# A change to a kernel

A Trainium2 kernel in Tile. Each change is traced through the code before it is run; then its result is given, and at the end why.

## The inputs

From the reference program:

~~~python
D_MODEL = 1024
BATCH = 1
SEQ = 1024
DEPTH = 1
GRID_W = 64
CTX_LEN = 256
H_A = 8
KV_A = 2
G_A = H_A // KV_A
DH_A = 64
WINDOW = 128
BLOCK = 128
BAND = BLOCK + 2 * WINDOW
H_B = 8
NOPE_B = 64
ROPE_B = 32
V_B = 64
Q_RANK = 384
KV_RANK = 256
MLA_SCALE = (NOPE_B + ROPE_B) ** -0.5
W_QA = H_A * DH_A
W_KA = KV_A * DH_A
W_VA = KV_A * DH_A
IN_WIDTHS = (W_QA, W_KA, W_VA, Q_RANK, KV_RANK, ROPE_B)
IN_DIM = sum(IN_WIDTHS)
SPLIT_POINTS = tuple(int(v) for v in np.cumsum(IN_WIDTHS)[:-1])
MIX_DIM = H_A * DH_A + H_B * V_B
N_EXPERTS = 16
CAP_FACTOR = 2
D_FF = 512
ROPE_BASE = 10000.0
EPS = 1e-6
kernel_name = "hybrid_swa_mla_ec_moe_dit"
_drawn_inputs = setup_inputs
def setup_inputs(seed: int = 0) -> dict:
    key = jax.random.key(seed)
    ks = jax.random.split(key, 20)
    f32 = jnp.float32
    L = DEPTH
    def nrm(k, shape, scale):
        return jax.random.normal(k, shape, f32) * scale
    return {
        "x": nrm(ks[0], (BATCH, SEQ, D_MODEL), 1.0),
        "c": nrm(ks[1], (BATCH, D_MODEL), 1.0),
        "ctx": nrm(ks[2], (BATCH, CTX_LEN, D_MODEL), 1.0),
        "c_ctx": nrm(ks[3], (D_MODEL,), 1.0),
        "w_mod": nrm(ks[4], (L, D_MODEL, 6 * D_MODEL), 0.5 * D_MODEL ** -0.5),
        "b_mod": nrm(ks[5], (L, 6 * D_MODEL), 0.01),
        "norm_attn": 1.0 + nrm(ks[6], (L, D_MODEL), 0.02),
        "norm_ffn": 1.0 + nrm(ks[7], (L, D_MODEL), 0.02),
        "w_in": nrm(ks[8], (L, D_MODEL, IN_DIM), D_MODEL ** -0.5),
        "sink": nrm(ks[9], (L, H_A), 0.5),
        "q_norm": 1.0 + nrm(ks[10], (L, Q_RANK), 0.02),
        "kv_norm": 1.0 + nrm(ks[11], (L, KV_RANK), 0.02),
        "w_q_up": nrm(ks[12], (L, Q_RANK, H_B * (NOPE_B + ROPE_B)), Q_RANK ** -0.5),
        "w_kv_up": nrm(ks[13], (L, KV_RANK, H_B * (NOPE_B + V_B)), KV_RANK ** -0.5),
        "w_out": nrm(ks[14], (L, MIX_DIM, D_MODEL), MIX_DIM ** -0.5),
        "w_router": nrm(ks[15], (L, D_MODEL, N_EXPERTS), D_MODEL ** -0.5),
        "w_gate": nrm(ks[16], (L, N_EXPERTS, D_MODEL, D_FF), D_MODEL ** -0.5),
        "w_up": nrm(ks[17], (L, N_EXPERTS, D_MODEL, D_FF), D_MODEL ** -0.5),
        "w_down": nrm(ks[18], (L, N_EXPERTS, D_FF, D_MODEL), D_FF ** -0.5),
        "norm_final": 1.0 + nrm(ks[19], (D_MODEL,), 0.02),
    }
def setup_inputs(seed=0):
    import zlib
    import numpy as np
    out = dict(_drawn_inputs(seed))
    spreads = {}
    factors = {'ctx': 3.433,
     'b_mod': 8.0,
     'norm_attn': 8.0,
     'norm_ffn': 8.0,
     'sink': 8.0,
     'q_norm': 8.0,
     'kv_norm': 8.0,
     'w_q_up': 3.516,
     'norm_final': 2.836}
    for name, (base, spread) in spreads.items():
        noise = np.random.default_rng([zlib.crc32(name.encode()), seed]).standard_normal(out[name].shape)
        drawn = base * np.exp(spread * noise) if base else spread * noise
        out[name] = __import__('jax').numpy.asarray(drawn.astype(out[name].dtype))
    for name, factor in factors.items():
        out[name] = (out[name] * factor).astype(out[name].dtype)
    return out
~~~

## The kernel

This version passes the check below. Parts that the changes do not touch are left out, as marked.

~~~python
from contextlib import ExitStack
import numpy as np
import concourse.bass as bass
import concourse.tile as tile
from concourse import mybir
from concourse._compat import with_exitstack
from concourse.masks import make_identity
F32 = mybir.dt.float32
F32R = mybir.dt.float32r
BF = mybir.dt.bfloat16
I32 = mybir.dt.int32
AF = mybir.ActivationFunctionType
OP = mybir.AluOpType
# ... lines 14 to 16 left out
D = 1024
S = 1024
CL = 256
NT = 8
NCT = 2
NK = NT + NCT
WIN = 1440
HA = 8
HB = 8
SC_A = 0.125
# ... lines 27 to 29 left out
DFF = 512
EPS = 1e-6
NEG = -1e30
def f32(ap):
    return ap.bitcast(F32)
# ... lines 35 to 37 left out
def tile_backbone(ctx: ExitStack, tc, x, c, ctxt, c_ctx, w_mod, b_mod, norm_attn, norm_ffn, w_in,
# ... lines 39 to 47 left out
    class Pool:
        def __init__(self, name, side="left", space=None):
            kw = dict(name=name, bufs=1, side=side, reuse_waits="tile")
            if space is not None:
                kw["space"] = space
            self.g = tc.tile_pool(**kw)
            self.p = self.g.__enter__()
        def tile(self, shape, dt, name, bufs=1, tag=None):
            return self.p.tile(shape, dt, name=name, tag=tag or name, bufs=bufs)
        def close(self):
            self.g.__exit__(None, None, None)
# ... lines 59 to 62 left out
    def copy(eng, o, i, scale=None):
        if eng is act:
            if scale is None:
                act.activation(o, i, AF.Copy)
            else:
                act.activation(o, i, AF.Copy, scale=scale)
# ... lines 69 to 73 left out
    dram = Pool("dram", space=DRAM)
# ... lines 75 to 77 left out
    rcd = dram.tile([HA + HB, S], F32, "rcd")
    mrd = dram.tile([1, 2 * D], F32, "mrd")
    modd = dram.tile([4, D], F32, "modd")
    con = Pool("con")
# ... lines 82 to 92 left out
    sinkb = con.tile([128, HA], F32, "sinkb")
    nc.sync.dma_start(out=sinkb, in_=row(sink, 0, HA, 128))
    sink8 = con.tile([128, HA], F32, "sink8")
    ones = con.tile([128, 128], F32, "ones")
    dve.memset(ones, 1.0)
    neghalf = con.tile([128, 1], F32, "neghalf")
    pool.memset(neghalf, -0.5)
    def rstd_of(p, ss, n):
        r = p.tile([128, 1], F32, "rstd", bufs=4)
        pool.tensor_scalar(r, ss, 1.0 / n, EPS, op0=OP.mult, op1=OP.add)
        pool.tensor_tensor(out=r, in0=r, in1=neghalf, op=OP.pow)
        return r
    p1b = Pool("p1b")
# ... lines 106 to 111 stand in the diff
    ra = p1c.tile([128, NT, 128], F32, "ra")
    qa = p1a.tile([128, NT, 512], F32, "qa")
    ka = p1a.tile([128, NK, 128], F32, "ka")
    va = p1a.tile([128, NK, 128], F32, "va")
    mq = p1a.tile([128, 3, 128], F32, "mq")
    mlr = p1a.tile([128, 2, 128], BF, "mlr")
    ph1 = Pool("ph1")
    shb = ph1.tile([128, D], F32, "shb")
    scb = ph1.tile([128, D], F32, "scb")
    ph1b = Pool("ph1b")
    wmp = Pool("wmp", side="right")
    psa = Pool("psa", space=PSUM)
    def bank(tag, shape=(128, 512)):
        return psa.tile(list(shape), F32, tag, bufs={"s": 3, "x": 2, "m": 3}[tag])
# ... lines 126 to 128 left out
    pst = bank("m", (128, 21))
# ... lines 130 to 132 left out
    act.activation(csv, vc[:, 0:16], AF.Exp, scale=-1.0)
    dve.tensor_scalar(csv, csv, 1.0, None, op0=OP.add)
# ... lines 135 to 145 left out
    psm = [bank(t, (4, 512)) for t in ("s", "s", "s", "x")]
# ... lines 147 to 154 left out
    for k in range(8):
        wmh = wmp.tile([128, 2 * D], F32R, "wmh", bufs=2)
        wml = wmp.tile([128, 2 * D], F32R, "wml", bufs=2)
        for q in range(2):
            wm = ph1b.tile([128, D], F32, "wm", bufs=4, tag="big")
            nc.sync.dma_start(out=wm, in_=wmr[k * 128:(k + 1) * 128, q * D:(q + 1) * D])
            sl = slice(q * D, (q + 1) * D)
            split(act, dve, wmh[:, sl], wml[:, sl], wm)
            for w_ in (wmh, wml):
                for n in (2 * q, 2 * q + 1):
                    pe.matmul(psm[n], c4v[:, :, k], w_[:, n * 512:(n + 1) * 512], start=False,
                              stop=(k == 7 and w_ is wml))
# ... lines 167 to 169 left out
    def mod_finish():
        for n in (2, 3, 0, 1):
            copy((act, dve)[n % 2], mr[:, n * 512:(n + 1) * 512], psm[n])
        for o in (D, 0):
            for n in range(2):
                pb = bank("m")
                pe.matmul(pb, sel[:, 0:1].to_broadcast([4, 128]),
                          mr[:, o + n * 512:o + (n + 1) * 512], start=True, stop=True)
                sl = slice(n * 512, (n + 1) * 512)
                if o:
                    dve.scalar_tensor_tensor(scb[:, sl], pb, 1.0, scb[:, sl], op0=OP.add, op1=OP.mult)
# ... lines 181 to 184 left out
    def stats(t):
        xt = xts[t]
        ss = ph1b.tile([128, 1], F32, "ss", bufs=2)
        hb = ph1b.tile([128, 2, 8, 128], F32R, "hb", bufs=2)
        act.activation(hb[:, 0].rearrange("p a b -> p (a b)"), xt, AF.Square, accum_out=ss)
        rst[t] = (rstd_of(ph1b, ss, D), hb)
    def front(t, fast=False):
        if t == NT:
            nab = ph1b.tile([128, D], F32, "nab", bufs=4, tag="big")
            nc.sync.dma_start(out=nab, in_=row(norm_attn, 0, D, 128))
            nc.sync.dma_start(out=scb, in_=mrd[0:1, D:].to_broadcast([128, D]))
            nc.sync.dma_start(out=shb, in_=mrd[0:1, 0:D].to_broadcast([128, D]))
            dve.scalar_tensor_tensor(scb, scb, 1.0, nab, op0=OP.add, op1=OP.mult)
        if t not in rst:
            stats(t)
        xt = xts.pop(t)
        r, hb = rst.pop(t)
# ... lines 202 to 204 left out
    def trans(t):
        h, hh, hl = hT[t]
        for b in range(2):
            pt = bank("m").rearrange("p (a b) -> p a b", a=4)
# ... lines 209 to 211 left out
            split(act, dve, hh[:, 4 * b:4 * b + 4], hl[:, 4 * b:4 * b + 4], pt)
    def rope(dst, src, tab, w, nh, eng):
        n = w // 4
        t1 = ph1b.tile([128, 512], F32, "rt1")[:, :nh * w]
        t2 = ph1b.tile([128, 512], F32, "rt2")[:, :nh * w]
        s3 = src
        v = lambda a: a.rearrange("p (h w) -> p h w", w=w)
        dve.tensor_mul(v(t1), s3, tab[:, None, 0:w].to_broadcast([128, nh, w]))
# ... lines 220 to 223 left out
        for cc in range(2):
            dve.tensor_mul(t5[:, :, :, cc], s5[:, :, :, 1 - cc],
                           sn[:, None, :, cc].to_broadcast([128, nh, 2, n]))
        eng.tensor_add(dst, v(t1), v(t2))
    def proj(ts, hook=None):
        pss = []
        for t in ts:
            lat = t < NT
            groups = [(0, 512), (512, 512), (1024, 416)] if lat else [(512, 256), (1152, 288)]
            pss.append((groups, [bank(g) for g in (("s", "s", "s") if t % 2 == 0 else ("x", "x", "m"))[:len(groups)]]))
        for k in range(8):
            if hook is not None:
                hook(k)
            for t, (groups, ps) in zip(ts, pss):
                h, hh, hl = hT[t]
                for m, (st, mv) in enumerate(((hh, wih), (hh, wil), (hl, wih))):
                    for (o, n), p in zip(groups, ps):
                        pe.matmul(p[:, :n], st[:, k], mv[k][:, o:o + n], start=(k == 0 and m == 0),
                                  stop=(k == 7 and m == 2))
# ... lines 243 to 257 stand in the diff
            pool.tensor_add(ss[:, 3:4], ss[:, 1:2], ss[:, 2:3])
            rq = rstd_of(ph1b, ss[:, 3:4], 384)
            rope(qa[:, t].rearrange("p (h w) -> p h w", w=64),
                 ps[0].rearrange("p (h w) -> p h w", w=64), ra[:, t], 64, 8, pool)
            rope(ka[:, kt].rearrange("p (h w) -> p h w", w=64),
                 pk[:, 0:128].rearrange("p (h w) -> p h w", w=64), ra[:, t], 64, 2, pool)
            rope(kr[:, kt].rearrange("p (h w) -> p h w", w=32),
                 pz[:, 384:416].rearrange("p (h w) -> p h w", w=32), rb[:, t], 32, 1, dve)
            act.activation(cq[:, t, 0:256], pk[:, 256:512], AF.Copy, scale=rq)
            act.activation(cq[:, t, 256:384], pz[:, 0:128], AF.Copy, scale=rq)
        else:
            act.activation(ka[:, kt], pk[:, 0:128], AF.Copy)
            act.activation(kr[:, kt], pz[:, 256:288], AF.Copy)
        act.activation(ckv[:, kt], pz[:, o:o + 256], AF.Copy, scale=rk)
# ... lines 272 to 274 left out
    def win_load(i):
        k, q = divmod(i, 2)
        wst_[i] = ph1b.tile([128, D], F32, "wst", bufs=4, tag="big")[:, :HW]
        nc.sync.dma_start(out=wst_[i], in_=winr[k * 128:(k + 1) * 128, q * HW:(q + 1) * HW])
    def win_split(k):
        h_ = phw.tile([128, WIN], F32R, f"wih{k}")
        l_ = phw.tile([128, WIN], F32R, f"wil{k}")
        for q in range(2):
            sl = slice(q * HW, (q + 1) * HW)
            split(act, pool if k % 2 and q else dve, h_[:, sl], l_[:, sl], wst_.pop(2 * k + q))
        wih.append(h_)
        wil.append(l_)
    def late_consts():
        pool.memset(mq, 0.0)
        pool.affine_select(out=mq[:, 0], in_=mq[:, 0], pattern=[[1, 128]], compare_op=OP.is_ge, fill=NEG,
                           base=0, channel_multiplier=-1)
        pool.affine_select(out=mq[:, 2], in_=mq[:, 2], pattern=[[-1, 128]], compare_op=OP.is_ge, fill=NEG,
                           base=0, channel_multiplier=1)
        dve.tensor_copy(mlr[:, 0], mq[:, 2])
        dve.tensor_copy(mlr[:, 1], mq[:, 0])
        dve.tensor_scalar(sink8, sinkb, 1.0 / SC_A, None, op0=OP.mult)
# ... lines 296 to 301 left out
    phw = Pool("phw", side="right")
# ... lines 303 to 324 left out
    for o in (0, D):
        for n in range(2):
            pb = bank("m", (1, 512))
            pe.matmul(pb, sel[:, 1:2], mr[:, o + n * 512:o + (n + 1) * 512], start=True, stop=True)
            act.activation(mr[0:1, o + n * 512:o + (n + 1) * 512], pb, AF.Copy)
    nc.sync.dma_start(out=mrd, in_=mr[0:1, :])
    front(2)
    trans(2)
    evac(0, ps01[0])
    front(3)
    late_consts()
    for t in range(2, NK):
        ps = proj((t,), lambda k, t=t: trans(t + 1) if k == 5 and t + 1 < NK else None)[0]
        if t == 2:
            evac(1, ps01[1])
# ... lines 340 to 373 stand in the diff
            r = pl.tile([64, S], F32, "rbc", bufs=1)[:, c0:c1]
            nc.sync.dma_start(out=r, in_=rcd[hh:hh + 1, c0:c1].to_broadcast([64, c1 - c0]))
            st["r"] = r
        def s2():
            for hf in halves:
                o = 512 * hf
                pool.tensor_mul(ou[0:64, o:o + 512], ou[0:64, o:o + 512], st["r"][:, o - c0:o - c0 + 512])
                nc.sync.dma_start(out=mixd[hf][hh * 64:(hh + 1) * 64, :], in_=ou[0:64, o:o + 512])
        return list(zip(delay, (s0, s1, s2)))
    class Runner:
        def __init__(self):
            self.at = {}
            self.u = 0
        def add(self, u, f):
            self.at.setdefault(u, []).append(f)
        def run(self, units, emit_s, emit_pv, la):
            n = len(units)
            st = {}
            for u in range(n + la):
                self.u = u
                for f in self.at.pop(u, []):
                    f()
                if u < n:
                    st[u] = emit_s(u, units[u])
                if u >= la:
                    emit_pv(u - la, units[u - la], st.pop(u - la))
# ... lines 400 to 404 left out
    def softmax_parts(pl, ps, n, scale):
        pf = pl.tile([128, 512], F32, "pf", bufs=PB[0])
        ph = pl.tile([128, 512], F32R, "ph", bufs=PB[1])
        lo = pl.tile([128, 512], F32R, "pl", bufs=PB[1])
        act.activation(ph[:, :n], ps[:, :n], AF.Exp, scale=scale)
        act.activation(pf[:, :n], ps[:, :n], AF.Exp, scale=scale)
        return pf, ph, lo
    kst = [pk.tile([128, NK * 128], F32R, f"ks{g}") for g in range(2)]
    k1t = [pk.tile([65, NK * 128], F32R, f"k1{g}") for g in range(2)]
    vah = pk.tile([128, NK, 2, 130], F32R, "vah")
    vas = va.rearrange("p t (g d) -> p t g d", g=2)
    def va_prep(t0, t1):
        dve.tensor_copy(vah[:, t0:t1, :, 0:64], vas[:, t0:t1])
        pool.tensor_sub(vah[:, t0:t1, :, 66:130], vas[:, t0:t1], f32(vah[:, t0:t1, :, 0:64]))
    def ka_prep(t0, t1):
        n = (t1 - t0) * 128
        pt = bank("m")
        for t in range(t0, t1):
            pe.transpose(pt[:, (t - t0) * 128:(t - t0 + 1) * 128], ka[:, t], ident)
        sl = slice(t0 * 128, t1 * 128)
        act.activation(kst[0][0:64, sl], pt[0:64, :n], AF.Copy)
        dve.tensor_sub(kst[0][64:128, sl], pt[0:64, :n], f32(kst[0][0:64, sl]))
        act.activation(kst[1][64:128, sl], pt[64:128, :n], AF.Copy)
        dve.tensor_copy(kst[1][0:64, sl], f32(kst[1][64:128, sl]))
# ... lines 429 to 435 stand in the diff
        steps = []
        q2, ql, mx, nm = {}, {}, {}, {}
        def alloc():
            for h in hs:
                q2[h] = pk.tile([128, S], F32R, "q2", bufs=4)
                ql[h] = pk.tile([65, S], F32R, "ql", bufs=4)
                QA[h] = (q2[h], ql[h])
                mx[h] = pk.tile([128, 8, 2], F32, "mx", bufs=4)
            nm["v"] = pk.tile([128, 16], F32, "nm", bufs=2)
        steps.append(alloc)
        def tr(b):
            pt = bank("m")
            for j in range(4):
                pe.transpose(pt[:, j * 128:(j + 1) * 128],
                             qa[:, 4 * b + j, pair * 128:(pair + 1) * 128], ident)
            sl = slice(b * 512, (b + 1) * 512)
            a, bb = hs
            act.activation(q2[a][0:64, sl], pt[0:64], AF.Copy)
            act.activation(q2[a][64:128, sl], pt[0:64], AF.Copy)
            dve.tensor_sub(ql[a][0:64, sl], pt[0:64], f32(q2[a][0:64, sl]))
# ... lines 456 to 462 stand in the diff
                pe.matmul(pm[:, j], q2[h][0:64, (t + j) * 128:(t + j + 1) * 128], kst[g][0:64, 0:256],
                          start=True, stop=True)
            dve.tensor_reduce(out=mx[h][:, t:t + 2, 0], in_=pm, axis=AX.X, op=OP.max)
        def mxb(h, t):
            j0, j1 = max(t - 1, 0), min(t + 2, NT)
            n = (j1 - j0) * 128
            pm = bank("m")
            pe.matmul(pm[:, :n], q2[h][0:64, t * 128:(t + 1) * 128],
                      kst[g][0:64, (NCT + j0) * 128:(NCT + j1) * 128], start=True, stop=True)
            junk = pk.tile([128, 384], F32, "mjunk")
            mo = j0 - (t - 1)
            dve.tensor_tensor_reduce(out=junk[:, :n], in0=pm[:, :n],
                                     in1=mq[:, mo:mo + (j1 - j0)].rearrange("p a b -> p (a b)"),
                                     scale=1.0, scalar=-3e38, op0=OP.add, op1=OP.max,
                                     accum_out=mx[h][:, t, 1:2])
        for h in hs:
            for t in range(0, NT, 2):
                steps.append(lambda h=h, t=t: (mxc(h, t), mxb(h, t)))
                steps.append(lambda h=h, t=t: mxb(h, t + 1))
        def fin():
            for i, h in enumerate(hs):
                v = nm["v"][:, 8 * i:8 * i + 8]
                dve.tensor_max(v, mx[h][:, :, 0], mx[h][:, :, 1])
                dve.tensor_scalar(v, v, sink8[:, h:h + 1], -1.0, op0=OP.max, op1=OP.mult)
        def fin2():
            pt = bank("m")
            pe.transpose(pt[:16, :128], nm["v"], ident)
            rr = pk.tile([16, 128], F32R, "rr", bufs=2)
# ... lines 491 to 497 stand in the diff
        for hf in range(2):
            lst = [(0, 512 * hf, 512 * hf + 512, None)]
            for j in range(NT):
                b0, b1 = max(j - 1, 4 * hf), min(j + 1, 4 * hf + 3)
                if b0 <= b1:
                    lst.append((NCT + j, b0 * 128, (b1 + 1) * 128, j))
            lst.append((1, 512 * hf, 512 * hf + 512, None))
            for i, (kc, q0, q1, j) in enumerate(lst):
                units.append((h, hf, kc, q0, q1, j, i == 0, i == len(lst) - 1))
    R = Runner()
    per_pair = len(units) // 4
    wqh = ph2.tile([128, 3, 768], F32R, "wqh")
    wql = ph2.tile([128, 3, 768], F32R, "wql")
    cqh = ph2.tile([128, 3, S], F32R, "cqh")
    cql = ph2.tile([128, 3, S], F32R, "cql")
# ... lines 513 to 519 stand in the diff
        act.activation(cqh[:, k, sl], pt, AF.Copy, scale=vc[:, 16 + k:17 + k])
        dve.scalar_tensor_tensor(cql[:, k, sl], pt, vc[:, 16 + k:17 + k], f32(cqh[:, k, sl]),
                                 op0=OP.mult, op1=OP.subtract)
    def q_up(t, g):
        pq = bank("s")
        for k in range(3):
            for m, (st, mv) in enumerate(((cqh, wqh), (cqh, wql), (cql, wqh))):
                pe.matmul(pq[:, :384], st[:, k, t * 128:(t + 1) * 128], mv[:, k, g * 384:(g + 1) * 384],
                          start=(k == 0 and m == 0), stop=(k == 2 and m == 2))
        s3 = pq[:, :384].rearrange("p (h w) -> p h w", w=96)
        d3 = qb[:, t, g * 384:(g + 1) * 384].rearrange("p (h w) -> p h w", w=96)
        act.activation(d3[:, :, 0:64], s3[:, :, 0:64], AF.Copy)
        t1 = ph2.tile([128, 4, 32], F32, "t1", bufs=2)
        t2 = ph2.tile([128, 4, 32], F32, "t2", bufs=2)
        dve.tensor_mul(t1, s3[:, :, 64:96], rb[:, t, None, 0:32].to_broadcast([128, 4, 32]))
        v5 = lambda a: a.rearrange("p h (a c n) -> p h a c n", a=2, c=2)
        sn = rb[:, t, 32:64].rearrange("p (a c n) -> p a c n", a=2, c=2)
        for cc in range(2):
# ... lines 538 to 566 stand in the diff
    macc = [mac.tile([128, D], F32, f"macc{j}") for j in range(4)]
    for j in range(4):
        pool.memset(macc[j], 0.0)
        nc.sync.dma_start(out=macc[j][0:1, :], in_=row(b_mod, (2 + j) * D, D, 1))
    pend = []
    def mod_acc():
# ... lines 573 to 589 stand in the diff
        h, hf, kc, q0, q1, j, first, last = un
        g = h // 4
        q2, ql = QA[h]
        n = q1 - q0
        ps = bank("s")
        ks = slice(kc * 128, (kc + 1) * 128)
        masks = []
        if j is not None:
            for m, b in ((0, j + 1), (1, j - 1)):
                if q0 <= b * 128 < q1:
                    masks.append((m, b * 128 - q0))
        pe.matmul(ps[:, :n], kst[g][:, ks], q2[:, q0:q1], start=True, stop=False)
        pe.matmul(ps[:, :n], k1t[g][:, ks], ql[:, q0:q1], start=False, stop=not masks)
        for i, (m, o) in enumerate(masks):
            pe.matmul(ps[:, o:o + 128], identb, mlr[:, m], start=False, stop=i == len(masks) - 1)
        pf, ph, lo = softmax_parts(pa, ps, n, SC_A)
        (dve if u % 2 else pool).tensor_sub(lo[:, :n], pf[:, :n], f32(ph[:, :n]))
        return ph, lo
    def pv_a(u, un, pp):
        h, hf, kc, q0, q1, j, first, last = un
        g = h // 4
        ph, lo = pp
        n = q1 - q0
        if first:
            xo[h, hf] = bank("x", (65, 512))
        xx = xo[h, hf]
        o = q0 - 512 * hf
        pe.matmul(xx[:, o:o + n], vah[:, kc, g, 0:65], ph[:, :n], start=first, stop=False)
        pe.matmul(xx[0:64, o:o + n], vah[:, kc, g, 66:130], ph[:, :n], start=False, stop=False)
        pe.matmul(xx[:, o:o + n], vah[:, kc, g, 0:65], lo[:, :n], start=False, stop=last)
        if last:
            if hf == 0:
# ... lines 622 to 632 stand in the diff
            pb = bank("m", (1, 512))
            pe.matmul(pb, ones[:, 0:1], macc[j][:, n * 512:(n + 1) * 512], start=True, stop=True)
            act.activation(macc[j][0:1, n * 512:(n + 1) * 512], pb, AF.Copy)
        nc.sync.dma_start(out=modd[j:j + 1, :], in_=macc[j][0:1, :])
    pa.close()
    mac.close()
    pk.close()
    p1a.close()
    wms = Pool("wms", side="right")
    pbk = Pool("pbk", side="right")
    kn = pbk.tile([128, 4, NK * 128], F32, "kn")
    vb = pbk.tile([128, NK, 512], F32, "vb")
    khs = [pbk.tile([97, NK * 128], F32R, f"kh{i}") for i in range(2)]
    kls = [pbk.tile([96, NK * 128], F32R, f"kl{i}") for i in range(2)]
    pbq = Pool("pbq", side="right")
    ph2 = Pool("ph2b")
    wkv = wms.tile([128, 2, D], F32, "wst0")
    nc.sync.dma_start(out=wkv, in_=w_kv_up.rearrange("l (k p) e -> p (l k) e", p=128))
    cvh = ph2.tile([128, 2, NK * 128], F32R, "cvh")
    cvl = ph2.tile([128, 2, NK * 128], F32R, "cvl")
    wkh = ph2.tile([128, 2, 512], F32R, "wkh")
    wkl = ph2.tile([128, 2, 512], F32R, "wkl")
    wvh = ph2.tile([128, 2, 512], F32R, "wvh")
    wvl = ph2.tile([128, 2, 512], F32R, "wvl")
    TG = ((0, 4), (4, 8), (8, 10))
    def ckv_trans(t0, t1, k):
        n = (t1 - t0) * 128
        sl = slice(t0 * 128, t1 * 128)
        pt = bank("m")
        for t in range(t0, t1):
            pe.transpose(pt[:, (t - t0) * 128:(t - t0 + 1) * 128], ckv[:, t, k * 128:(k + 1) * 128], ident)
        act.activation(cvh[:, k, sl], pt[:, :n], AF.Copy, scale=vc[:, 19 + k:20 + k])
        dve.scalar_tensor_tensor(cvl[:, k, sl], pt[:, :n], vc[:, 19 + k:20 + k], f32(cvh[:, k, sl]),
                                 op0=OP.mult, op1=OP.subtract)
    def kr_trans(t0, t1):
        n = (t1 - t0) * 128
        sl = slice(t0 * 128, t1 * 128)
        pt = bank("s")
# ... lines 671 to 676 left out
    def kn_mm(pr, t0, t1):
        n = (t1 - t0) * 128
        sl = slice(t0 * 128, t1 * 128)
        pt = bank("s")
        for k in range(2):
            for m, (st, mv) in enumerate(((wkh, cvh), (wkl, cvh), (wkh, cvl))):
                pe.matmul(pt[:, :n], st[:, k, pr * 128:(pr + 1) * 128], mv[:, k, sl],
                          start=(k == 0 and m == 0), stop=(k == 1 and m == 2))
        act.activation(kn[:, pr, sl], pt[:, :n], AF.Copy)
    def v_mm(t):
        pt = bank("x")
        for k in range(2):
            for m, (st, mv) in enumerate(((cvh, wvh), (cvh, wvl), (cvl, wvh))):
                pe.matmul(pt, st[:, k, t * 128:(t + 1) * 128], mv[:, k], start=(k == 0 and m == 0),
# ... lines 691 to 703 left out
    for q in range(2):
        dve.tensor_copy(khs[q][96:97, :], ones[0:1, 0:1].to_broadcast([1, NK * 128]))
    vh = [pbq.tile([128, NK, 130], F32R, f"vh{i}") for i in range(2)]
    for i in range(2):
        dve.tensor_copy(vh[i][:, :, 64], ones[:, 0:NK])
    QB = {}
    def prep_b(h):
        st = {}
        kh, kl, vv = khs[h % 2], kls[h % 2], vh[h % 2]
        steps = []
        def kprep():
# ... lines 715 to 718 left out
            else:
                scr = pbq.tile([128, NK * 128], F32R, "scr")
# ... lines 721 to 727 left out
        def alloc():
            st["q"] = pbq.tile([97, S], F32R, "qh", bufs=2)
            st["l"] = pbq.tile([96, S], F32R, "ql", bufs=2)
            QB[h] = (st["q"], st["l"], kh, kl, vv)
            st["m"] = pbq.tile([128, 8, 3], F32, "mx", bufs=2)
        def tr(b):
            pt = bank("m")
            for j in range(4):
                pe.transpose(pt[:96, j * 128:(j + 1) * 128], qb[:, 4 * b + j, h * 96:(h + 1) * 96], ident)
            sl = slice(b * 512, (b + 1) * 512)
            act.activation(st["q"][0:96, sl], pt[:96], AF.Copy)
            dve.tensor_sub(st["l"][:, sl], pt[:96], f32(st["q"][0:96, sl]))
        def mxp(t, j):
            pm = bank("m")
            pe.matmul(pm, st["q"][0:96, t * 128:(t + 1) * 128], kh[0:96, j * 512:(j + 1) * 512],
                      start=True, stop=True)
            dve.tensor_reduce(out=st["m"][:, t, j:j + 1], in_=pm, axis=AX.X, op=OP.max)
        def mxq(t):
            pm = bank("m").rearrange("p (a b) -> p a b", a=2)
            for j in range(2):
                pe.matmul(pm[:, j], st["q"][0:96, (t + j) * 128:(t + j + 1) * 128], kh[0:96, 1024:1280],
                          start=True, stop=True)
            dve.tensor_reduce(out=st["m"][:, t:t + 2, 2], in_=pm, axis=AX.X, op=OP.max)
        def fin():
            nm = pbq.tile([128, 8], F32, "nm", bufs=2)
            dve.tensor_reduce(out=nm, in_=st["m"], axis=AX.X, op=OP.max)
            dve.tensor_scalar(nm, nm, -1.0, None, op0=OP.mult)
            st["nm"] = nm
        def fin2():
            nm = st["nm"]
            pt = bank("m")
            pe.transpose(pt[:8, :128], nm, ident)
            rr = pbq.tile([8, 128], F32R, "rr", bufs=2)
            act.activation(rr, pt[:8, :128], AF.Copy)
            pool.dma_start(out=st["q"][96:97, :], in_=rr)
        steps += [kprep, alloc, lambda: tr(0), lambda: tr(1), vprep]
        for t in range(0, NT, 2):
            for tt in (t, t + 1):
                for j in range(2):
                    steps.append(lambda t=tt, j=j: mxp(t, j))
            steps.append(lambda t=t: mxq(t))
        steps += [fin, lambda: None, fin2]
        return steps
    units = [(h, hf, kc, kc == 0, kc == NK - 1) for h in range(HB) for hf in range(2) for kc in range(NK)]
    per = 2 * NK
    sb = prep_b(0)
    fill = [lambda t=t: v_mm(t) for t in range(NK)]
    fill += [lambda pr=pr, g=g: kn_mm(pr, *g) for pr in range(1, 4) for g in TG]
    fill.append(kr_copy)
    vp = sb.pop(4)
    for f in sb[:4]:
        f()
        fill.pop(0)()
    sb = sb[4:]
    while sb or fill:
        if fill:
            fill.pop(0)()
        if sb:
            sb.pop(0)()
    vp()
    ph2.close()
    pbt = Pool("pbt")
    PB[:] = [2, 4]
    for h in range(1, HB):
        steps = prep_b(h)
        for i, f in enumerate(steps):
            R.add((h - 1) * per + 2 + i * (per - 6) // len(steps), f)
    wof = {}
    slots = []
    def stage():
        n = len(slots)
        slots.append(n)
# ... lines 800 to 805 left out
    for k in range(0, 8, 2):
        R.add(40 + 5 * k, lambda k=k: load_wo(k))
    def s_b(u, un):
        h, hf, kc, first, last = un
        qh, ql, kh, kl, vv = QB[h]
        ps = bank("s")
        ks = slice(kc * 128, (kc + 1) * 128)
        qs = slice(hf * 512, (hf + 1) * 512)
        pe.matmul(ps, kh[:, ks], qh[:, qs], start=True, stop=False)
        pe.matmul(ps, kh[0:96, ks], ql[:, qs], start=False, stop=False)
        pe.matmul(ps, kl[:, ks], qh[0:96, qs], start=False, stop=True)
        pf, ph, lo = softmax_parts(pbt, ps, 512, SC_B)
        (dve if u % 2 else pool).tensor_sub(lo, pf, f32(ph))
        return ph, lo
    def pv_b(u, un, pp):
# ... lines 821 to 823 left out
        if first:
            xo[h, hf] = bank("x", (65, 512))
# ... lines 826 to 829 left out
        if last:
            if hf == 0:
                OU[h] = pbt.tile([65, S], F32, "ou", bufs=2)
            act.activation(OU[h][:, 512 * hf:512 * hf + 512], xx, AF.Copy)
            if h == HB - 1:
                for d, f in finish_steps(pbt, h, OU[h], None, (hf,), (1, 3, 5)):
                    R.add(R.u + d, f)
            elif hf == 1:
                for d, f in (finish_steps(pbt, h, OU[h], None)):
                    R.add(R.u + d, f)
    R.run(units, s_b, pv_b, 3)
# ... lines 841 to 844 left out
    pso = Pool("pso", space=PSUM)
    qbp.close()
    p1b.close()
    wms2 = Pool("wms2", side="right")
    mod = Pool("mod", side="right")
# ... lines 850 to 852 left out
    po = Pool("po")
    MX, MS, OS = {}, {}, {}
    def load_mix(g):
# ... lines 856 to 859 left out
        for t in (2 * g, 2 * g + 1):
            xt = po.tile([128, D], F32, "xres", bufs=4)
            nc.sync.dma_start(out=xt, in_=xr[t * 128:(t + 1) * 128])
            xs.append(xt)
# ... lines 864 to 873 left out
    def wo_split(k):
# ... lines 875 to 877 left out
        wow.append((a, b))
# ... lines 879 to 889 left out
    nc.sync.dma_start(out=gab, in_=modd[0:1].to_broadcast([128, D]))
    nc.sync.dma_start(out=scf, in_=modd[2:3].to_broadcast([128, D]))
    nc.sync.dma_start(out=nfb, in_=row(norm_ffn, 0, D, 128))
    nc.sync.dma_start(out=shf, in_=modd[1:2].to_broadcast([128, D]))
    dve.scalar_tensor_tensor(scf, scf, 1.0, nfb, op0=OP.add, op1=OP.mult)
# ... lines 895 to 897 left out
    nc.sync.dma_start(out=gfb, in_=modd[3:4].to_broadcast([128, D]))
    def omm(t, k0, k1):
# ... lines 900 to 903 left out
        for k in range(k0, k1):
            for m, (a, b) in enumerate(((mh, 0), (mh, 1), (ml, 0))):
# ... lines 906 to 908 left out
    def oev(t):
        xt = MX[t // 2][1][t % 2]
        pp = OS[t]
        ss = po.tile([128, 2], F32, "ss", bufs=2)
        h2 = po.tile([128, D + NE], F32, "h2", bufs=2)
        for n in range(2):
# ... lines 915 to 917 left out
            act.activation(h2[:, sl], xt[:, sl], AF.Square, accum_out=ss[:, n:n + 1])
        pool.tensor_add(ss[:, 0:1], ss[:, 0:1], ss[:, 1:2])
        r = rstd_of(po, ss[:, 0:1], D)
# ... lines 921 to 937 left out
    wk = [mod.tile([NE, n], F32, f"wk{i}") for i, n in enumerate((512, 384, 384))]
# ... lines 939 to 948 left out
    def tk_run(n):
        for _ in range(min(n, len(TK))):
            TK.pop(0)()
    def rout(t):
        h2 = OS.pop(t)
        th = TH.pop(t)
# ... lines 955 to 961 left out
        act.activation(lg[:, NE:], pr, AF.Exp, bias=nm[:, 0:1], accum_out=nm[:, 1:2])
# ... lines 963 to 966 left out
        pt = pso.tile([NE, 128], F32, "q", bufs=1)
# ... lines 968 to 975 left out
    seq = []
    for e in range(NE):
        seq += [(e, 0, k) for k in range(8)]
        if e >= 1:
            seq += [(e - 1, 1, k) for k in range(4)]
    seq += [(NE - 1, 1, k) for k in range(4)]
    staged, W = {}, {}
    def w_load(i):
        if i >= len(seq) or seq[i][2] % 2:
            return
        e, kind, k = seq[i]
        st = stage()
        if kind == 0:
            s4 = st.rearrange("p a (k f) -> p a k f", k=2)
# ... lines 990 to 992 left out
        else:
            nc.sync.dma_start(out=st, in_=dr[e][:, k:k + 2])
            s4 = st.rearrange("p k (a f) -> p k a f", a=2)
# ... lines 996 to 1018 left out
    psx = Pool("psx", space=PSUM)
    wmoe = Pool("wmoe", side="right")
    pm = Pool("pm")
    def w_split(i):
        if i >= len(seq):
            return
        src = staged.pop(i)
# ... lines 1026 to 1031 left out
    pe.transpose(pth, m8[:, 7:8].to_broadcast([NE, 128]), ident[:NE, :NE])
# ... lines 1033 to 1035 left out
    thb = thr[:, None, :].to_broadcast([128, NT, NE])
# ... lines 1037 to 1041 left out
    pool.affine_select(out=tri, in_=onesb, pattern=[[1, 128]], compare_op=OP.is_gt, fill=0.0, base=0,
                       channel_multiplier=-1)
    slot = pm.tile([128, CAP], F32, "slot")
    pool.iota(slot, pattern=[[1, CAP]], base=0, channel_multiplier=0, allow_small_or_imprecise_dtypes=True)
    tv = pm.tile([128, NT, 2], BF, "tv")
    pool.iota(tv[:, :, 0], pattern=[[0, NT]], base=0, channel_multiplier=1, allow_small_or_imprecise_dtypes=True)
    pool.iota(tv[:, :, 1], pattern=[[128, NT]], base=0, channel_multiplier=0, allow_small_or_imprecise_dtypes=True)
# ... lines 1049 to 1053 left out
    for j in range(NT - 1):
        pe.matmul(pp[:, :, j + 1:], onesb, ge[:, :, j:j + 1].to_broadcast([128, 2, NT - 1 - j, NE]),
# ... lines 1056 to 1063 left out
    dve.scalar_tensor_tensor(pos[:, 0], pp[:, 0], -BIG, ge[:, 0], op0=OP.add, op1=OP.mult)
    dve.tensor_add(pos[:, 1], pp[:, 1], ng[:, None, :].to_broadcast([128, NT, NE]))
    dve.scalar_tensor_tensor(pos[:, 1], pos[:, 1], -BIG, ge[:, 1], op0=OP.add, op1=OP.mult)
    dve.tensor_add(pos[:, 0], pos[:, 0], pos[:, 1])
    dve.tensor_scalar(pos[:, 0], pos[:, 0], BIG, None, op0=OP.add)
    XG, IDX, XT, VAL, OH = {}, {}, {}, {}, {}
    def onehot(e):
        if e % 4 == 0:
            OH[e // 4] = pm.tile([128, NT, 4, CAP], BF, "oh")
        dve.tensor_tensor(out=OH[e // 4][:, :, e % 4], in0=slot[:, None, :].to_broadcast([128, NT, CAP]),
                          in1=pos[:, 0, :, e:e + 1].to_broadcast([128, NT, CAP]), op=OP.is_equal)
    def pick(e, n):
# ... lines 1076 to 1083 left out
        for j in range(n):
            pe.matmul(pj[:, j:j + 1], i2[:, j * CAP:(j + 1) * CAP], ones[0:2, 0:1], start=True, stop=True)
# ... lines 1086 to 1094 left out
    def tx(e):
        xg = XG.pop(e)
# ... lines 1097 to 1109 left out
    def gu_step(i, e, k):
# ... lines 1111 to 1113 left out
        w = W.pop(i)
        for m, (a, b) in enumerate(((th, 0), (th, 1), (tl, 0))):
# ... lines 1116 to 1118 left out
        if k == 7:
            XT.pop(e)
            pa_, pu_ = acc.pop(e)
            sg = pm.tile([128, DFF], F32, "sg", bufs=1)
            act.activation(sg, pa_, AF.Silu)
            hh = pm.tile([128, DFF], F32, "hmid", bufs=2)
            dve.tensor_mul(hh, sg, pu_)
            GU[e] = hh
    def h_trans(e):
        hh = GU.pop(e).rearrange("s (p k) -> s k p", k=4)
        pt = psx.tile([128, 512], F32, "t", bufs=2)
        for j in range(4):
            pe.transpose(pt[:, j * 128:(j + 1) * 128], hh[:, j], ident)
# ... lines 1132 to 1136 left out
    def d_step(i, e, k):
# ... lines 1138 to 1140 left out
        py = acc[e]
        w = W.pop(i)
        for m, (a, b) in enumerate(((th, 0), (th, 1), (tl, 0))):
            for n in range(2):
                pe.matmul(py[n], a[:, k], w[b][:, n], start=(k == 0 and m == 0), stop=(k == 3 and m == 2))
        if k == 3:
            HT.pop(e)
            acc.pop(e)
            yt = pm.tile([128, D], F32, "yt", bufs=2)
            val = VAL.pop(e)
# ... lines 1151 to 1160 left out
            else:
                pool.indirect_dma_start(out=accd[:, :], out_offset=bass.IndirectOffsetOnAxis(ap=IDX[e], axis=0),
                                        in_=yt, in_offset=None, compute_op=OP.add)
# ... lines 1164 to 1183 left out
    fin = {}
    for i, (e, kind, k) in enumerate(seq):
# ... lines 1186 to 1188 left out
        if i == len(seq) - LD:
# ... lines 1190 to 1203 left out
        else:
            if e == NE - 1 and k == 0:
                h_trans(e)
            if e == NE - 2:
                if k == 0:
                    for t in range(0, NT, 2):
                        st = stage()
                        nc.sync.dma_start(out=st, in_=accd[t * 128:(t + 2) * 128].rearrange("(a p) d -> p a d", p=128))
                        fin[t], fin[t + 1] = st[:, 0], st[:, 1]
# ... lines 1213 to 1215 left out
    for t in range(NT):
        a = fin[t]
        pf_ = [psx.tile([128, 512], F32, ("a", "u", "y0", "y1")[n + 2 * (t % 2)], bufs=2 - t % 2) for n in range(2)]
        for n in range(2):
            for j, e in enumerate(LATE):
                for m in range(2):
                    pe.matmul(pf_[n], OT[e][:, t], Y[e][m][:, n], start=(j == 0 and m == 0), stop=(j == 1 and m == 1))
        ss = pm.tile([128, 2], F32, "fss", bufs=4)
        for n in range(2):
            sl = slice(n * 512, (n + 1) * 512)
            dve.tensor_add(a[:, sl], pf_[n], a[:, sl])
            junk = pm.tile([128, DFF], F32, "sg")
            act.activation(junk, a[:, sl], AF.Square, accum_out=ss[:, n:n + 1])
        pool.tensor_add(ss[:, 0:1], ss[:, 0:1], ss[:, 1:2])
        r = rstd_of(pm, ss[:, 0:1], D)
# ... lines 1231 to 1240 left out
def _rope_tables(half, nf):
    pos_all = np.arange(S)
    inv = (np.float32(10000.0) ** (-np.arange(nf, dtype=np.float32) / np.float32(nf))).astype(np.float32)
# ... lines 1244 to 1253 left out
def kernel(**inputs):
# ... lines 1255 to 1258 left out
    def add(name, a):
        a = np.ascontiguousarray(a)
        arrays[f"in_{name}_dram"] = a
        args.append(nc.dram_tensor(f"in_{name}_dram", a.shape, mybir.dt.from_np(a.dtype),
                                   kind="ExternalInput").ap())
    for name in _INS:
        add(name, inputs[name])
    add("rope_a", _rope_tables(32, 16))
    add("rope_b", _rope_tables(16, 8))
    args.append(nc.dram_tensor("out_0_dram", (1, S, D), F32, kind="ExternalOutput").ap())
# ... lines 1269 to 1272 left out
~~~

## The check

Each version is built for the chip and then run in the instruction-level simulator with its race detector on. The run must end, and the outputs must be finite and agree with the reference within bounds. A version can fail by a data race, a semaphore race, a deadlock, NaN or inf, wrong values, a read of memory that it has not written, or a refusal by the build. The simulator fills memory that was never written with NaN and refuses most reads of bytes that still belong to an earlier tile. Tile gives a tile its slot at its first write; tiles of one tag take their slots in the order in which the code first writes them, while other ready work may be reordered; a deadlock over slots is found when the kernel is built.

## Change 1, to the kernel above

~~~diff
--- before.py
+++ after.py
@@ -106,6 +106,7 @@
     ckv = p1b.tile([128, NK, 256], F32, "ckv")
     kr = p1b.tile([128, NK, 32], F32, "kr")
     rb = p1b.tile([128, NT, 64], F32, "rb")
+    cjunk = p1b.tile([128, 256], F32, "cjunk")
     p1a = Pool("p1a", side="right")
     p1c = Pool("p1c", side="right")
     cq = p1c.tile([128, NT, 384], F32, "cq")
@@ -243,15 +244,16 @@
         return [ps for _, ps in pss]
     def evac(t, ps):
         lat = t < NT
+        pl = ph1b if lat else p1b
         kt = t + NCT if lat else t - NT
         pk = ps[1] if lat else ps[0]
         pz = ps[2] if lat else ps[1]
         act.activation(va[:, kt], pk[:, 128:256], AF.Copy)
-        junk = ph1b.tile([128, 512], F32, "rt1")
-        ss = ph1b.tile([128, 4], F32, "ss2", bufs=2)
+        junk = ph1b.tile([128, 512], F32, "rt1") if lat else cjunk
+        ss = pl.tile([128, 4], F32, "ss2", bufs=2)
         o = 128 if lat else 0
         act.activation(junk[:, 0:256], pz[:, o:o + 256], AF.Square, accum_out=ss[:, 0:1])
-        rk = rstd_of(ph1b, ss[:, 0:1], 256)
+        rk = rstd_of(pl, ss[:, 0:1], 256)
         if lat:
             act.activation(junk[:, 0:256], pk[:, 256:512], AF.Square, accum_out=ss[:, 1:2])
             act.activation(junk[:, 256:384], pz[:, 0:128], AF.Square, accum_out=ss[:, 2:3])
@@ -340,34 +342,29 @@
         if t + 2 < NK:
             load_x(t + 2)
             front(t + 2)
-        evac(t, ps)
+        if t < NK - 1:
+            evac(t, ps)
     phw.close()
     ph1b.close()
     ph1.close()
     qbp = Pool("qbp")
     qb = qbp.tile([128, NT, 768], F32, "qb")
     pk = Pool("pk")
-    ph2 = Pool("ph2")
+    ph2 = Pool("ph2", side="right")
     wq = ph2.tile([128, 3, 768], F32, "wq")
     nc.sync.dma_start(out=wq, in_=w_q_up.rearrange("l (k p) e -> p (l k) e", p=128))
-    def finish_steps(pl, h, ou, a_row, halves=(0, 1), delay=(1, 6, 13)):
+    def finish_steps(pl, h, ou, e8, halves=(0, 1), delay=(1, 6, 13)):
         st = {}
-        hh = h if a_row is not None else HA + h
+        hh = h if e8 is not None else HA + h
         c0, c1 = 512 * halves[0], 512 * halves[-1] + 512
         n = (c1 - c0) // 128
         def s0():
             l8 = pl.tile([128, 8], F32, "l8", bufs=3)[:, :n]
             nc.scalar.dma_start(out=l8, in_=ou[64:65, c0:c1])
             st["l"] = l8
-            if a_row is not None:
-                n8 = pl.tile([128, 8], F32, "n8", bufs=3)[:, :n]
-                nc.scalar.dma_start(out=n8, in_=f32(a_row[:, c0:c1]))
-                st["n"] = n8
         def s1():
             l8 = st["l"]
-            if a_row is not None:
-                e8 = pl.tile([128, 8], F32, "e8", bufs=3)[:, :n]
-                act.activation(e8, st["n"], AF.Exp, scale=SC_A, bias=sinkb[:, h:h + 1])
+            if e8 is not None:
                 dve.tensor_add(l8, l8, e8)
             dve.reciprocal(l8, l8)
             nc.sync.dma_start(out=rcd[hh:hh + 1, c0:c1].rearrange("a (p j) -> (a p) j", j=n), in_=l8)
@@ -429,7 +426,8 @@
         dve.tensor_sub(kst[1][64:128, sl], pt[64:128, :n], f32(kst[1][64:128, sl]))
         for g in range(2):
             pool.tensor_copy(k1t[g][0:64, sl], f32(kst[g][0:64, sl]))
-    QA = {}
+    QA, E8 = {}, {}
+    FK = 2
     def prep_a(pair):
         g = pair // 2
         hs = (2 * pair, 2 * pair + 1)
@@ -456,7 +454,7 @@
             act.activation(q2[bb][64:128, sl], pt[64:128], AF.Copy)
             act.activation(q2[bb][0:64, sl], pt[64:128], AF.Copy)
             dve.tensor_sub(ql[bb][0:64, sl], pt[64:128], f32(q2[bb][64:128, sl]))
-        steps += [lambda: tr(0), lambda: tr(1)]
+        steps += [lambda: tr(0), lambda: None, lambda: tr(1), lambda: None, lambda: None]
         def mxc(h, t):
             pm = bank("m").rearrange("p (a b) -> p a b", a=2)
             for j in range(2):
@@ -491,7 +489,12 @@
             act.activation(rr, pt[:16, :128], AF.Copy)
             for i, h in enumerate(hs):
                 pool.dma_start(out=ql[h][64:65, :], in_=rr[8 * i:8 * i + 8, :])
-        steps += [fin, lambda: None, fin2]
+                E8[h] = pk.tile([128, 8], F32, "e8", bufs=6)
+                nc.sync.dma_start(out=E8[h], in_=f32(rr[8 * i:8 * i + 8, :]))
+        def fin3():
+            for h in hs:
+                act.activation(E8[h], E8[h], AF.Exp, scale=SC_A, bias=sinkb[:, h:h + 1])
+        steps += [fin, lambda: None, fin2, lambda: None, lambda: None, fin3]
         return steps
     units = []
     for h in range(HA):
@@ -513,7 +516,7 @@
     def wq_split(k):
         split(act, pool, wqh[:, k], wql[:, k], wq[:, k])
     def cq_trans(b, k):
-        pt = bank("x")
+        pt = bank("x" if b else "s")
         for j in range(4):
             pe.transpose(pt[:, j * 128:(j + 1) * 128], cq[:, 4 * b + j, k * 128:(k + 1) * 128], ident)
         sl = slice(512 * b, 512 * b + 512)
@@ -538,29 +541,32 @@
             dve.tensor_mul(v5(t2)[:, :, :, cc], v5(s3[:, :, 64:96])[:, :, :, 1 - cc],
                            sn[:, None, :, cc].to_broadcast([128, 4, 2, 8]))
         pool.tensor_add(d3[:, :, 64:96], t1, t2)
-    for k in range(3):
-        wq_split(k)
-    ka_prep(0, 4)
-    ka_prep(4, 8)
-    ka_prep(8, 10)
+    ka_prep(2, 6)
+    wq_split(0)
+    cq_trans(0, 0)
+    ka_prep(6, 10)
+    wq_split(1)
+    cq_trans(0, 1)
+    wq_split(2)
+    cq_trans(0, 2)
+    evac(NK - 1, ps)
     for g in range(2):
-        dve.tensor_copy(k1t[g][64:65, :], ones[0:1, 0:1].to_broadcast([1, NK * 128]))
+        pool.tensor_copy(k1t[g][64:65, :], ones[0:1, 0:1].to_broadcast([1, NK * 128]))
     sa = prep_a(0)
-    for f in sa[:3]:
+    fill = [lambda t=t, g=g: q_up(t, g) for t in range(4) for g in range(2)]
+    fill = [x for i in range(3) for x in (fill[i], lambda k=i: cq_trans(1, k))] + fill[3:]
+    fill += [lambda t=t, g=g: q_up(t, g) for t in range(4, 8) for g in range(2)]
+    fill.insert(8, lambda: dve.tensor_copy(vah[:, :, :, 64], ones[:, 0:2 * NK].rearrange("p (a b) -> p a b", b=2)))
+    for i, t in enumerate((0, 5)):
+        fill.insert(10 + 3 * i, lambda t=t: va_prep(t, t + 5))
+    fill.insert(1, lambda: ka_prep(0, 2))
+    seq = []
+    nf, ns = len(fill) - FK, len(sa)
+    for i in range(max(nf, ns)):
+        seq += fill[i * nf // ns:(i + 1) * nf // ns] if i < ns else []
+        seq += sa[i:i + 1]
+    for f in seq + fill[nf:]:
         f()
-    sa = sa[3:]
-    for k in range(3):
-        cq_trans(0, k)
-    fill = [lambda b=1, k=k: cq_trans(b, k) for k in range(3)]
-    fill = [lambda t=t, g=g: q_up(t, g) for t in range(4) for g in range(2)] + fill
-    fill += [lambda t=t, g=g: q_up(t, g) for t in range(4, 8) for g in range(2)]
-    fill.append(lambda: dve.tensor_copy(vah[:, :, :, 64], ones[:, 0:2 * NK].rearrange("p (a b) -> p a b", b=2)))
-    fill += [lambda t=t: va_prep(t, t + 5) for t in (0, 5)]
-    while sa or fill:
-        if fill:
-            fill.pop(0)()
-        if sa:
-            sa.pop(0)()
     ph2.close()
     p1c.close()
     mac = Pool("mac")
@@ -573,17 +579,17 @@
         k, j, wm = pend.pop(0)
         dve.scalar_tensor_tensor(macc[j], wm, cs[:, 0, k:k + 1], macc[j], op0=OP.mult, op1=OP.add)
     def mod_step(k, j):
-        wm = mac.tile([128, D], F32, "wm2", bufs=2)
+        wm = mac.tile([128, D], F32, "wm2", bufs=4)
         nc.sync.dma_start(out=wm, in_=wmr[k * 128:(k + 1) * 128, (2 + j) * D:(3 + j) * D])
         pend.append((k, j, wm))
-        if len(pend) > 1:
+        if len(pend) > 2:
             mod_acc()
     pa = Pool("pa")
     for pr in range(1, 4):
         steps = prep_a(pr)
         base = (pr - 1) * per_pair
         for i, f in enumerate(steps):
-            R.add(base + 8 + i * (per_pair - 16) // len(steps), f)
+            R.add(base + 2 + i * (per_pair - 8) // len(steps), f)
     xo = {}
     OU = {}
     def s_a(u, un):
@@ -622,11 +628,12 @@
                 OU[h] = pa.tile([65, S], F32, "ou", bufs=2)
             act.activation(OU[h][:, 512 * hf:512 * hf + 512], xx, AF.Copy)
             if hf == 1:
-                for d, f in (finish_steps(pa, h, OU[h], QA[h][1][64:65, :])):
+                for d, f in (finish_steps(pa, h, OU[h], E8[h])):
                     R.add(R.u + d, f)
     for i in range(32):
         R.add(2 + i * 2, lambda i=i: mod_step(i // 4, i % 4))
-    R.add(2 + 64, mod_acc)
+    for i in range(2):
+        R.add(2 + 64 + 2 * i, mod_acc)
     R.run(units, s_a, pv_a, 4)
     for j in range(4):
         for n in range(2):
~~~

### Trace

1. The hunks, in order.
 - `cjunk` [128,256] F32 is added to `p1b`.
 - `evac` takes `ss2`, `rstd` and junk from `p1b`/`cjunk` for context tiles (t = 8, 9).
 - `evac(9)` leaves the loop. `ph2` moves to the right side. `finish_steps` takes `e8` in place of `a_row`, and its `n8`/`e8` tiles go.
 - `E8` and `FK = 2` are added, with no-op steps around `tr`.
 - `fin2` adds a DMA from `rr` into `E8[h]` (pk tag `e8`, 6 slots), and `fin3` applies Exp in place.
 - `cq_trans` uses tag `s` for b = 0 and `x` for b = 1.
 - The prologue is reordered, and row 64 of `k1t` moves to `pool`.
 - `wm2` has 4 slots with lag 2, `prep_a` steps are spaced again, and a second trailing `mod_acc` is added.

2. Late `evac(9)`: does it touch a closed pool? For t = 9, `lat` is False. `junk` is `cjunk`, `ss` is `pl.tile` with `pl = p1b`, and `rk = rstd_of(pl, ...)`. The `rope` calls, which use `ph1b`, are in the latent branch. Its writes go to `va`, `ka`, `kr` and `ckv` in `p1a` and `p1b`, both still open. Only `ss[:, 0:1]` is read, after `accum_out` writes it. `cjunk` is only written. No closed pool is used.

3. May `p1b` gain tags `ss2` and `rstd` at `evac(8)`, with `ph1` and `ph1b` above it on the left? The old code had `pk` then `ph2` on the left, and allocated `kst`, `k1t` and `vah` from `pk` afterwards. That is the same pattern of allocating from a lower open pool, so the builder supports it.

4. Which PSUM banks does `evac(9)` hold? For t = 9 (odd) with two groups, `("x", "x", "m")[:2]` gives both `x` banks. Before `evac(NK - 1, ps)` come `ka_prep(2, 6)` and `ka_prep(6, 10)` on `m`, and `cq_trans(0, k)` on `s`. Nothing asks for `x`. The `s` banks of t = 8 are freed by `evac(8)` inside the loop. `cq_trans(1, k)` asks for `x` only after `evac(9)`. `ps` still names t = 9, since the intervening assignments to that name are local to nested functions. There is no cycle over slots.

5. Are the `ka` columns written before they are transposed? Latent t writes kt = t + 2, so columns 2..9 come from t = 0..7, all evacuated. Columns 0 and 1 come from t = 8 and 9. `ka_prep(0, 2)` is in `fill`, after `evac(9)`.

6. The interleave by hand. The first list has 8 entries. The comprehension makes q, c0, q, c1, q, c2 and five more q: 11. Eight more q_up give 19, `vah` ones 20, two `va_prep` 22 and `ka_prep(0, 2)` at index 1 gives 23. So nf = 21.
 - `sa` has alloc, tr, none, tr, none, none (6), 16 maximum steps and 6 closing steps: ns = 28.
 - i = 0 gives `alloc`; i = 1 gives q_up(0,0), tr(0); i = 2 gives `ka_prep(0, 2)`; i = 3 gives cq_trans(1,0), tr(1).
 - The first `mxc`, which reads `kst[g][0:64, 0:256]`, is at i = 6, after its writer.
 - The last trip, i = 27, takes fill[20:21] and `fin3`; then fill[21:] runs two q_up.
 - q_up for t = 4 to 7 follows all three `cq_trans(1, k)`, and every `wq_split` and `cq_trans(0, k)` precedes `fill`. No use comes before its writer.

7. Pool stack on the right: `p1a`, `p1c`, then `phw` closed, then `ph2`. `ph2.close()` precedes `p1c.close()`, so the nesting holds. `ph2` reuses bytes of `phw`, whose last readers are the t = 9 matmuls, issued earlier. These reuse waits point backward.

8. Space in the prologue.
 - Right: `p1a` 28672, `p1c` 16384, `ph2` 27648 + 24576 + 2048 = 54272; sum 99328.
 - Left: `p1b` about 14.6 thousand, `qbp` 24576, `pk` about 66.8 thousand; sum near 106 thousand.
 - Together about 205.3 thousand, plus `con`, whose tiles are partly left out. The Trainium skill's SBUF page gives about 208 KiB usable (212992 bytes). The growth here is about 1.4 KiB, mainly `cjunk`.
 - In the attention stage `wm2` adds 8192: `mac` 32768, `p1a` 28672, `pa` near 33 thousand if `PB` is [2, 4], for about 200 thousand. `PB`'s first value and part of `con` are left out, so the total cannot be closed. Some room shows on these figures.

9. The `E8` DMA: does `[8, 128]` into `[128, 8]` give the right order? `rr` row 8i + r, column c holds query 128r + c, so its flat order is query order. Destination partition p, column j takes query 8p + j. `l8` is filled from `ou[64:65, c0:c1]` flat in the same order. The old `n8` came from `ql` row 64, itself a flat copy of these `rr` rows. The values and the layout agree.
 The Trainium skill's DMA page warns of an SBUF pattern whose later dim steps partitions. Both written operands here step partitions in dim 0 only, so the warning does not apply to them as written.

10. Lifetimes of `E8`. For pairs 1 to 3 the steps lie at base + 2 + i·20//28, since per_pair = 112/4 = 28. `fin2` (i = 24) is at base + 19 and `fin3` (i = 27) at base + 21. The pair's first `s_a` is at base + 28. Pair 3 reuses pair 0's slots at u = 75; pair 0's last read is `s1` at 27 + 4 + 6 = 37. Six slots suffice. Pair 2's `q2` and `ql` are allocated at u = 30; pair 0's last `s_a` is u = 27, and the late `a_row` read has gone. First writes within each tag follow code order.

11. `mod_step`: at i = 2, `pend` has 3 and one is consumed; after i = 31 at u = 64 two remain. `mod_acc` at u = 66 and 68 empties it. At most three tiles are live in four slots. `macc` is complete before its reduction.

12. `pool.tensor_copy(k1t[g][64:65, :], ones[0:1, 0:1]...)`: both operands are in SBUF, which GpSimd may use. Input partition 0 and output partition 64 belong to different cores. Does that break? The Trainium skill says each core works on its own 16 partitions for ordinary compute but states no ban on differing start partitions for a copy. Row 64 is disjoint from the `[0:64]` writes and `ones` was written long before by `dve`. The stale-read warning needs a preceding Pool writer of the bytes read, and there is none. This stays a residual doubt about the builder.

13. Weighing. No use before write, slot cycle or value change was found. The riskiest new access is the late read of t = 9's `x` banks, closed by `pt = bank("x" if b else "s")`. Residual risks are the shifted Pool copy and the unseen part of the space sum, both of which would be build refusals or wrong values. The forecast is a pass.

Verdict before the run: it passes the check (chance of passing: 77 in 100).

### Result

The version passed the check.

## Why change 1 passed

A near version deadlocked:

~~~text
DeadlockException: Deadlock detected!
Tile x_1682 (needed by I-1683, InstMatmult from kernel.py::521) is waiting for a slot of tag 'x' (without tag= or offset=, a tile's tag is its name) of pool 'psa' (bufs=2); all of that tag's slots are held by x_1594, x_1595.
If the tiles on a line above must be live at the same time, raise bufs= for their tag or give some of them another tag.
  line 1276, in kernel: with tile.TileContext(nc) as tc:
~~~

From that version to this one:

~~~diff
--- before.py
+++ after.py
@@ -517,5 +517,5 @@
         split(act, pool, wqh[:, k], wql[:, k], wq[:, k])
     def cq_trans(b, k):
-        pt = bank("x")
+        pt = bank("x" if b else "s")
         for j in range(4):
             pe.transpose(pt[:, j * 128:(j + 1) * 128], cq[:, 4 * b + j, k * 128:(k + 1) * 128], ident)
~~~

The fragile place is the late `evac(NK - 1, ps)`. For t = 9, `proj` takes `("x", "x", "m")[:2]`, so both slots of tag `x` stay held until that call has read them. All three `cq_trans(0, k)` calls stand before it in the code.

With `pt = bank("x")`, the first of them needs a third `x` bank. The near version's message says this: `x_1682` waits for a slot of `psa` (bufs=2), all held by `x_1594, x_1595`. By the numbering of the hunk below, line 521 is the `pe.transpose` of `cq_trans`. The consecutive pair fits the t = 9 banks, which `proj` takes together, and the blocked call is then `cq_trans(0, 0)`; the message itself names neither function. Their release needs the `evac` reads. The message states the blocked slots but not the rest of the cycle. It does not show what keeps those reads from going first, though they stand later in the code.

`pt = bank("x" if b else "s")` breaks this. Tag `s` has three banks: t = 8 took two, and `evac(8)` has read them in the loop. `cq_trans(1, k)` still asks for `x`, but runs from `fill`, after `evac(NK - 1, ps)`.

The rule, a tile needs a free slot of its tag at its first write, comes from the check's text and the message.

The trace in hindsight. The forecast was right. Step 4 decided it, by finding both `x` slots held across the first `cq_trans` calls; step 13 names the line that closes it.

Step 12 is false in "Input partition 0 and output partition 64 belong to different cores": cores are counted from each operand's start partition, so each one-row operand falls to core 0.

Recounted and right: 23 fill entries, nf = 21, ns = 28, per_pair = 28, `fin2` at u = 75, last read at 37.

The build's acceptance settles the space sum that step 8 left open and the Pool copy as far as build and simulator go. Step 8 rested on the left-out `con` tiles and first `PB` value. The copy on a chip was not run.

To carry over. When an evacuation is moved later past other work, list the PSUM tags its banks hold and check that no tile first written before it in the code needs a slot of a tag they fill.
